# A change to a kernel

A Trainium2 kernel in Tile. Each change is traced through the code before it is run; then its result is given, and at the end why.

## The inputs

From the reference program:

~~~python
D_MODEL = 2048
BATCH = 1
SEQ = 512
DEPTH = 1
GRID_W = 64
CTX_LEN = 256
D_MIX = D_MODEL
D_S5 = D_MIX // 2
D_CONV = D_MIX - D_S5
S5_GROUP = 16
S5_GROUPS = D_S5 // S5_GROUP
S5_STATE = 64
N_DIR = 2
CONV_WIDTH = 3
D_IN = 2 * D_S5 + 4 * D_CONV
DEEPNORM_ALPHA = (2.0 * DEPTH) ** 0.25
DEEPNORM_BETA = (8.0 * DEPTH) ** -0.25
LN_EPS = 1e-6
DT_MIN = 1e-3
DT_MAX = 1e-1
kernel_name = 'hybrid_s5_shortconv_deepnorm_dit'
_drawn_inputs = setup_inputs
def setup_inputs(seed: int = 0) -> dict:
    key = jax.random.key(seed)
    ks = jax.random.split(key, 24)
    f32 = jnp.float32
    def nrm(k, shape, s):
        return s * jax.random.normal(k, shape, f32)
    s5_a = (DEPTH, N_DIR, S5_GROUPS, S5_STATE)
    s5_b = (DEPTH, N_DIR, S5_GROUPS, S5_STATE, S5_GROUP)
    s5_c = (DEPTH, N_DIR, S5_GROUPS, S5_GROUP, S5_STATE)
    n_idx = jnp.arange(S5_STATE, dtype=f32)
    return {
        'x': nrm(ks[0], (BATCH, SEQ, D_MODEL), 1.0),
        'c': nrm(ks[1], (BATCH, D_MODEL), 1.0),
        'ctx': nrm(ks[2], (BATCH, CTX_LEN, D_MODEL), 1.0),
        'c_ctx': nrm(ks[3], (D_MODEL,), 1.0),
        'w_ada': nrm(ks[4], (DEPTH, D_MODEL, 3 * D_MODEL), 0.5 * D_MODEL ** -0.5),
        'b_ada': nrm(ks[5], (DEPTH, 3 * D_MODEL), 0.02),
        'w_in': nrm(ks[6], (DEPTH, D_MODEL, D_IN), D_MODEL ** -0.5),
        's5_a_re': -0.5 + nrm(ks[7], s5_a, 0.01),
        's5_a_im': math.pi * n_idx + nrm(ks[8], s5_a, 0.01),
        's5_log_dt': jax.random.uniform(ks[9], (DEPTH, N_DIR, S5_GROUPS), f32,
                                        math.log(DT_MIN), math.log(DT_MAX)),
        's5_b_re': nrm(ks[10], s5_b, (2 * S5_GROUP) ** -0.5),
        's5_b_im': nrm(ks[11], s5_b, (2 * S5_GROUP) ** -0.5),
        's5_c_re': nrm(ks[12], s5_c, S5_STATE ** -0.5),
        's5_c_im': nrm(ks[13], s5_c, S5_STATE ** -0.5),
        's5_d': nrm(ks[14], (DEPTH, D_S5), 1.0),
        'w_glu': nrm(ks[15], (DEPTH, D_S5, D_S5), D_S5 ** -0.5),
        'b_glu': nrm(ks[16], (DEPTH, D_S5), 0.02),
        'conv_w': nrm(ks[17], (DEPTH, CONV_WIDTH, D_CONV), CONV_WIDTH ** -0.5),
        'conv_b': nrm(ks[18], (DEPTH, D_CONV), 0.02),
        'w_out': nrm(ks[19], (DEPTH, D_MIX, D_MODEL), DEEPNORM_BETA * D_MIX ** -0.5),
        'ln_g': 1.0 + nrm(ks[20], (DEPTH, D_MODEL), 0.02),
        'ln_b': nrm(ks[21], (DEPTH, D_MODEL), 0.02),
    }
def setup_inputs(seed=0):
    import zlib
    import numpy as np
    out = dict(_drawn_inputs(seed))
    spreads = {}
    factors = {'ctx': 64.0,
     'c_ctx': 64.0,
     'b_ada': 6.986,
     's5_a_re': 64.0,
     's5_a_im': 64.0,
     's5_log_dt': 64.0,
     's5_b_re': 64.0,
     's5_b_im': 64.0,
     's5_c_re': 64.0,
     's5_c_im': 64.0,
     'w_glu': 6.407,
     'b_glu': 64.0,
     'conv_b': 32.255,
     'ln_g': 8.265,
     'ln_b': 7.949}
    for name, (base, spread) in spreads.items():
        noise = np.random.default_rng([zlib.crc32(name.encode()), seed]).standard_normal(out[name].shape)
        drawn = base * np.exp(spread * noise) if base else spread * noise
        out[name] = __import__('jax').numpy.asarray(drawn.astype(out[name].dtype))
    for name, factor in factors.items():
        out[name] = (out[name] * factor).astype(out[name].dtype)
    return out
~~~

## The kernel

This version passes the check below. Parts that the changes do not touch are left out, as marked.

~~~python
import math
from contextlib import ExitStack
import concourse.bass as bass
import concourse.tile as tile
from concourse import mybir
from concourse._compat import with_exitstack
F32 = mybir.dt.float32
F32R = mybir.dt.float32r
I32 = mybir.dt.int32
AF = mybir.ActivationFunctionType
OP = mybir.AluOpType
P = 128
D = 2048
KT = 16
SEQ = 512
CTX = 256
L = 8
NCH = 64
NCX = 32
NU = NCH + NCX
NG = 64
H = 16
ALPHA = 2.0 ** 0.25
EPS = 1e-6
MAGIC = 12582912.0
class _Clock:
    def __init__(self):
        self.t = {"pe": 0.0, "dve": 0.0, "act": 0.0, "pool": 0.0, "sp": 0.0}
        self.hw = 0.0
        self.wr, self.rd, self.who = {}, {}, {}
    @staticmethod
    def key(x):
        return getattr(x, "tensor", x).name
    def ready(self, *xs):
        return max(self.wr.get(self.key(x), 0.0) for x in xs)
    def free(self, x):
        k = self.key(x)
        return max(self.wr.get(k, 0.0), self.rd.get(k, 0.0))
class _Pool:
    def __init__(self, cm, clock):
        self._cm, self._c, self._rings = cm, clock, {}
    def __enter__(self):
        self._p = self._cm.__enter__()
        return self
    def __exit__(self, *a):
        return self._cm.__exit__(*a)
    def tile(self, shape, dt, name, tag=None, bufs=1):
        t = self._p.tile(shape, dt, name=name, tag=tag or name, bufs=bufs)
        ring = self._rings.setdefault(tag or name, [])
        ring.append(t)
        if len(ring) > bufs:
            self._c.rd[self._c.key(t)] = self._c.free(ring.pop(0))
        return t
class _Timed:
    def __init__(self, engine, name, clock):
        self._e, self._n, self._c = engine, name, clock
# ... lines 57 to 109 left out
):
    nc = tc.nc
    clk = _Clock()
    ck = clk.t
    ve, ac = _Timed(nc.vector, "dve", clk), _Timed(nc.scalar, "act", clk)
    pe, gp, sp = _Timed(nc.tensor, "pe", clk), _Timed(nc.gpsimd, "pool", clk), _Timed(nc.sync, "sp", clk)
    def pool(**k):
        return _Pool(tc.tile_pool(**k), clk)
    base = ctx.enter_context(pool(name="base", bufs=1))
    dram = ctx.enter_context(tc.tile_pool(name="dram", bufs=1, space=bass.MemoryType.DRAM))
    rest = pool(name="rest", bufs=1, side="right")
    prm = rest.__enter__()
    ctx.enter_context(tc.manual_schedule())
    Ud = dram.tile([8, L, P, NU], F32, name="Ud")
    Kd = dram.tile([8, 2, P, 15 * H], F32, name="Kd")
    Gd = dram.tile([8, P, 8, NCH], F32, name="Gd")
    Zd = dram.tile([8, P, SEQ], F32, name="Zd")
    Od = dram.tile([8, P, SEQ], F32, name="Od")
# ... lines 128 to 130 left out
    def slot(name, dt=F32):
        return base.tile([P, SEQ], dt, name=name, tag="hk", bufs=32)
    def cslot(name, dt=F32):
        return hcp.tile([P, CTX], dt, name=name, tag="hc", bufs=32)
    ident = base.tile([P, P], F32, name="ident")
    sel = base.tile([P, 2], F32, name="sel")
    selb = base.tile([P, P], F32, name="selb")
    cs = base.tile([P, KT, 32], F32, name="cs")
    ss = base.tile([P, 8, 4, 2], F32, name="ss")
    bss = base.tile([P, 8, 4], F32, name="bss")
    cvw = base.tile([P, 8, 3], F32, name="cvw")
    cvb = base.tile([P, 8], F32, name="cvb")
    bgl = base.tile([P, 8], F32, name="bgl")
    def tt(out, a, b, op, e=None):
        (e or ve).tensor_tensor(out, a, b, op=op)
    LA, SA = 7, 2
    raws, his = {}, {}
    items = []
    def add(src, consume):
        items.append((src, consume))
    st = {"load": 0, "split": 0, "pos": 0}
    def load():
        j = st["load"]
        r = base.tile([P, 512], F32, name="raw", tag="raw", bufs=5)
        sp.dma_start(r, items[j][0])
        raws[j] = r
        st["load"] += 1
    def ahead(i):
        while st["load"] < min(i + LA + 1, len(items)) or st["split"] < min(i + SA + 1, len(items)):
            if st["split"] < min(i + SA + 1, st["load"]):
                j = st["split"]
                hi = base.tile([P, 512], F32R, name="whi", tag="whi", bufs=3)
                lo = base.tile([P, 512], F32R, name="wlo", tag="wlo", bufs=3)
                r = raws.pop(j)
                ac.activation(hi, r, AF.Copy)
                tt(lo, r, hi.bitcast(F32), OP.subtract)
                his[j] = (hi, lo)
# ... lines 168 to 170 left out
    gens, pend = [], []
    def later(t, fn):
        pend.append((t, fn))
    def bg(slack=0.3):
        while True:
            moved = False
            for e in list(pend):
                if e[0] <= ck["pe"]:
                    pend.remove(e)
                    e[1]()
                    moved = True
            for g in list(gens):
                if ck["dve"] >= ck["pe"] + slack:
                    return
                try:
                    if next(g) != "stall":
                        moved = True
                        break
                except StopIteration:
                    gens.remove(g)
                    moved = True
                    break
            if not moved:
                return
    def until(cond):
        while not cond():
            yield "stall"
    def drain():
        while gens or pend:
            ck["pe"] += 0.5
            bg()
    def run_items(upto):
        while st["pos"] < upto:
            i = st["pos"]
            ahead(i)
            items[i][1](*his.pop(i))
            st["pos"] += 1
            bg()
    PW = prm.tile([P, 2, L, NG], F32, name="PW")
    MW = prm.tile([P, 2, 2, NG], F32, name="MW")
    MC = prm.tile([P, 2, 2, NG], F32, name="MC")
    MT = [prm.tile([P, 2, 2, NG], F32, name=f"MT{i}") for i in range(5)]
    dsk = prm.tile([P, NG], F32, name="dsk")
    def make_m(m, z):
        ve.tensor_copy(m[:, 0, 0], z[:, 0])
        ve.tensor_copy(m[:, 0, 1], z[:, 0])
        ve.tensor_copy(m[:, 1, 0], z[:, 1])
        ve.tensor_scalar(m[:, 1, 1], z[:, 1], -1.0, None, op0=OP.mult)
    def bc(ap, n):
        return ap.unsqueeze(1).to_broadcast([ap.shape[0], n] + list(ap.shape[1:]))
    def cmul(o, m, z, tmp):
        tt(tmp, m, bc(z, 2), OP.mult)
        tt(o, tmp[:, 0], tmp[:, 1, ::-1], OP.add)
    def s5_params(hp):
        lam = hp.tile([P, 3, NG], F32, name="lam")
        sp.dma_start(lam, lam_in)
        sp.dma_start(dsk, dsk_in)
        are, aim, ldt = lam[:, 0], lam[:, 1], lam[:, 2]
        n = 0
        def tmp():
            nonlocal n
            n += 1
            return hp.tile([P, NG], F32, name=f"pt{n}", tag="pt", bufs=22)
        def ts(o, a, s1, s2, o1, o2=None):
            if o2 is None:
                ve.tensor_scalar(o, a, s1, None, op0=o1)
            else:
                ve.tensor_scalar(o, a, s1, s2, op0=o1, op1=o2)
        def stt(o, a, s, b, o1, o2):
            ve.scalar_tensor_tensor(o, a, s, b, op0=o1, op1=o2)
        def rnd(o, a, mul, off):
            ts(o, a, mul, off, OP.mult, OP.add)
            ts(o, o, MAGIC, None, OP.add)
            ts(o, o, MAGIC, None, OP.subtract)
        def exp(o, v):
            xc, k, r, y, m = tmp(), tmp(), tmp(), tmp(), tmp()
            ki = hp.tile([P, NG], I32, name=f"ki{n}", tag="ki", bufs=2)
# ... lines 248 to 250 left out
            stt(r, k, 2.12194440e-4, r, OP.mult, OP.add)
            ts(y, r, 1.9875691500e-4, None, OP.mult)
            for cf in (1.3981999507e-3, 8.3334519073e-3, 4.1665795894e-2, 1.6666665459e-1, 0.5, 1.0):
                stt(y, y, cf, r, OP.add, OP.mult)
            ts(y, y, 1.0, None, OP.add)
            ts(k, k, 127.0, 8388608.0, OP.add, OP.mult)
            ve.tensor_copy(ki, k)
            tt(y, y, ki.bitcast(F32), OP.mult)
            ts(m, v, -87.0, None, OP.is_ge)
            tt(o, y, m, OP.mult)
        dt, e, th = tmp(), tmp(), tmp()
# ... lines 262 to 281 left out
        stt(c, c, -0.5, z, OP.add, OP.mult)
        ts(c, c, 1.0, None, OP.add)
        yield 0
        k2, k4, m1, m2, m3, sn, cn = (tmp() for _ in range(7))
# ... lines 286 to 304 left out
        pw = [hp.tile([P, 2, NG], F32, name=f"pw{i}", tag="pw", bufs=3) for i in range(3)]
        t4 = hp.tile([P, 2, 2, NG], F32, name="pt4")
        a1 = hp.tile([P, 2, NG], F32, name="a1")
        cf = hp.tile([P, 2, NG], F32, name="cf")
        tt(a1[:, 0], e, cn, OP.mult)
        tt(a1[:, 1], e, sn, OP.mult)
        M1 = hp.tile([P, 2, 2, NG], F32, name="M1")
# ... lines 312 to 351 left out
    def head():
        with pool(name="head", bufs=1) as hp, \
                pool(name="hps", bufs=1, space=bass.MemoryType.PSUM) as ps:
            c2 = hp.tile([P, KT, 2], F32, name="c2")
            sp.dma_start(c2, c2_in)
            jp = hp.tile([P, 512], I32, name="jp", tag="part")[:, :P]
# ... lines 358 to 368 left out
            def load_x(q):
                t = hp.tile([P, D], F32, name="xt", tag="wa", bufs=7)
                sp.dma_start(t, x_in[q * P:(q + 1) * P] if q < 4 else ctx_in[(q - 4) * P:(q - 3) * P])
                xt[q] = t
            def load_ada(jj, kq):
                t = hp.tile([P, D], F32, name="wa", tag="wa", bufs=7)
                gp.dma_start(t, wada_ss[jj, kq])
                return t.rearrange("p (k c) -> p k c", k=4)
            epst = hp.tile([P, 1], F32, name="epst")
# ... lines 378 to 382 left out
            def ada_ahead(n):
                nonlocal nload
                while nload < min(n, len(order)):
                    wa[order[nload]] = load_ada(*order[nload])
                    nload += 1
# ... lines 388 to 390 left out
            acc = [ps.tile([P, 512], F32, name=f"acc{i}") for i in range(6)]
            aps = ps.tile([P, 512], F32, name="aps")
            cps = ps.tile([P, 512], F32, name="cps")
            for k in range(KT):
                if k < 14:
                    xl[k], xc[k] = slot("xl"), cslot("xc")
                else:
                    xl[k] = hp.tile([P, SEQ], F32, name=f"xl{k}")
                    xc[k] = hp.tile([P, CTX], F32, name=f"xc{k}")
            sts, rss = {}, {}
            def stats(q):
                stt = hp.tile([P, 4, 6], F32, name="bst", tag="bst", bufs=2)
                mv = hp.tile([P, 2], F32, name="mv", tag="mv", bufs=3)
                for f in range(4):
                    ve.bn_stats(stt[:, f], xt[q][:, f * 512:(f + 1) * 512])
                    yield
                ve.bn_aggr(mv, stt)
                sts[q] = mv
                rss[q] = rstd_a(hp, mv[:, 1:2], epst)
                yield
            def norm(q):
                t = xt[q]
                yield from rstd_b(rss[q], sts[q][:, 1:2])
                ve.tensor_scalar(t, t, sts[q][:, 0:1], rss[q][:, 3:4], op0=OP.subtract, op1=OP.mult)
            def turn(q):
                t = xt[q]
                for k4 in range(4):
                    b = acc[(4 * q + k4) % 6]
                    for k in range(4):
                        kk = k4 * 4 + k
                        pe.transpose(b[:, k * P:(k + 1) * P], t[:, kk * P:(kk + 1) * P], ident)
                    for k in range(4):
                        kk = k4 * 4 + k
                        dst = xl[kk][:, q * P:(q + 1) * P] if q < 4 else xc[kk][:, (q - 4) * P:(q - 3) * P]
                        ac.activation(dst, b[:, k * P:(k + 1) * P], AF.Copy)
            def ada(jj, kq):
                w = wa.pop((jj, kq))
                for j in range(4):
                    pe.matmul(aps[32 * j:32 * j + 32], cs[:, kq * 4 + j], w[:, j], start=kq == 0, stop=kq == 3)
                ada_ahead(jj * 4 + kq + 8)
# ... lines 431 to 452 left out
            def do_k(k, whi, wlo, ms):
                lh, ll, ch, cl = hhi[k], hlo[k], chi[k], clo[k]
                for m in ms:
                    wh, wl = whi[:, m * P:(m + 1) * P], wlo[:, m * P:(m + 1) * P]
                    la = acc[m]
                    ca = acc[4 + m // 2][:, (m % 2) * 256:(m % 2) * 256 + 256]
                    for n_, (w, a, b) in enumerate(((wh, lh, ch), (wh, ll, cl), (wl, lh, ch))):
                        first, last = k == 0 and n_ == 0, k == KT - 1 and n_ == 2
                        pe.matmul(la, w, a, start=first, stop=last)
                        pe.matmul(ca, w, b, start=first and m % 2 == 0, stop=last and m % 2 == 1,
                                  skip_group_check=True)
            hbox["do_k"] = do_k
            def combine(jj):
                part = hp.tile([P, 512], F32, name="part", tag="part")
                ac.activation(part, aps, AF.Copy)
                for f in range(4):
                    pe.matmul(cps[:, 2 * f:2 * f + 2], part[:, f * P:(f + 1) * P], sel, start=True, stop=True)
                s = ss[:, jj]
                tt(s, cps[:, 0:8].rearrange("p (f m) -> p f m", f=4),
                   bss[:, jj].unsqueeze(2).to_broadcast([P, 4, 2]), OP.add)
                ve.tensor_scalar(s[:, 2:4], s[:, 2:4], 1.0, None, op0=OP.add)
            def modulate(k):
                jj, f = divmod(k, 2)
                hhi[k], hlo[k] = slot("hhi", F32R), slot("hlo", F32R)
                chi[k], clo[k] = cslot("chi", F32R), cslot("clo", F32R)
                for m, x, hi, lo in ((0, xl, hhi, hlo), (1, xc, chi, clo)):
                    sh, sc = ss[:, jj, f, m:m + 1], ss[:, jj, 2 + f, m:m + 1]
                    ac.activation(hi[k], x[k], AF.Identity, scale=sc, bias=sh)
                    ve.tensor_scalar(x[k], x[k], sc, sh, op0=OP.mult, op1=OP.add)
                    tt(lo[k], x[k], hi[k].bitcast(F32), OP.subtract)
            halves = [(k, ms) for k in range(KT) for ms in ((0, 1), (2, 3))]
            pos = 0
            def half():
                nonlocal pos
                k, ms = halves[pos]
                ahead(k)
                do_k(k, *his[k], ms)
                pos += 1
                if ms[0] == 2:
                    his.pop(k)
                    st["pos"] += 1
                bg()
# ... lines 495 to 507 left out
            for m in range(4):
                put_u(m, acc[m], acc[4 + m // 2][:, (m % 2) * 256:(m % 2) * 256 + 256],
                      hp.tile([P, D], F32, name="ut", tag="wa", bufs=7))
    def rstd_a(pool, var, epst):
        sd = pool.tile([P, 4], F32, name="sd", tag="sd", bufs=3)
        ac.activation(sd[:, 0:1], var, AF.Sqrt, bias=epst)
        return sd
    def rstd_b(sd, var):
        ve.reciprocal(sd[:, 1:2], sd[:, 0:1])
        yield
        ve.tensor_scalar(sd[:, 2:3], var, EPS, sd[:, 1:2], op0=OP.add, op1=OP.mult)
        yield
        tt(sd[:, 2:3], sd[:, 2:3], sd[:, 1:2], OP.mult)
        yield
        ve.tensor_scalar(sd[:, 2:3], sd[:, 2:3], -0.5, 1.5, op0=OP.mult, op1=OP.add)
        yield
        tt(sd[:, 3:4], sd[:, 2:3], sd[:, 1:2], OP.mult)
        yield
    def put_u(m, lat, cx, t):
        t = t[:, :L * NU].rearrange("p (s c) -> p s c", s=L)
        ac.activation(t[:, :, 0:NCH], lat.rearrange("p (s c) -> p s c", s=L), AF.Copy)
        ve.tensor_copy(t[:, :, NCH:NU], cx.rearrange("p (s c) -> p s c", s=L))
        ac.dma_start(Ud[m].rearrange("s p c -> p s c"), t)
    hbox, OB = {}, {}
    for k in range(KT):
        add(w_u[k], None)
    for m in range(4, 8):
        box = {}
        for pc in range(4):
            def f(whi, wlo, m=m, pc=pc, box=box):
                if pc == 0:
                    box["l"], box["c"] = bank(), bank()
                mm3(box["l"], whi, wlo, pc * 4, 4, hhi, hlo, KT)
                mm3(box["c"][:, :CTX], whi, wlo, pc * 4, 4, chi, clo, KT)
                if pc == 3:
                    put_u(m, box["l"], box["c"][:, :CTX], cvp.tile([P, L * NU], F32, name="ut", tag="cvs"))
            add(w_m[m - 4, pc], f)
    def conv_items(i, idx):
        box = {}
        def fin(w, ps):
            if w == 0:
                v = cvp.tile([P, 512], F32, name="cvv", tag="cvv", bufs=2)
                ac.activation(v, ps, AF.Copy)
                box["v"] = v
            elif w == 1:
                s = cvp.tile([P, L * NU], F32, name="cvs", tag="cvs")[:, 0:640].rearrange("p (b c) -> p b c", c=NCH)
                box["s"] = s
                tt(s[:, 1:9], ps.rearrange("p (s c) -> p s c", s=L), box["v"].rearrange("p (s c) -> p s c", s=L), OP.mult)
                b0 = s[:, 0].rearrange("p (r c) -> p r c", c=8)
                b9 = s[:, 9].rearrange("p (r c) -> p r c", c=8)
                b1 = s[:, 1].rearrange("p (r c) -> p r c", c=8)
                b8 = s[:, 8].rearrange("p (r c) -> p r c", c=8)
                gp.memset(b0[:, :, 0:1], 0.0)
                gp.memset(b9[:, :, 7:8], 0.0)
                gp.tensor_copy(b0[:, :, 1:8], b8[:, :, 0:7])
                gp.tensor_copy(b9[:, :, 0:7], b1[:, :, 1:8])
                cv = cvp.tile([P, 512], F32, name="cvt", tag="cvt", bufs=2)
                box["cv"] = cv
                c3 = cv.rearrange("p (s c) -> p s c", s=L)
                ac.activation(c3, s[:, 1:9], AF.Identity, scale=cvw[:, i, 1:2], bias=cvb[:, i:i + 1])
                ve.scalar_tensor_tensor(c3, s[:, 0:8], cvw[:, i, 0:1], c3, op0=OP.mult, op1=OP.add)
                ve.scalar_tensor_tensor(c3, s[:, 2:10], cvw[:, i, 2:3], c3, op0=OP.mult, op1=OP.add)
            elif w == 2:
                tt(box["cv"], ps, box["cv"], OP.mult)
            else:
                z = cvp.tile([P, 512], F32, name="cvv", tag="cvv", bufs=2)
                ac.activation(z, ps, AF.Silu)
                cv = box["cv"]
                tt(cv, cv, z, OP.mult)
                later(clk.ready(cv), lambda: sp.dma_start(Od[i], cv))
        for w in range(4):
            for pc in range(4):
                def f(whi, wlo, w=w, pc=pc):
                    if pc == 0:
                        box["p"] = bank()
                    mm3(box["p"], whi, wlo, pc * 4, 4, hhi, hlo, KT)
                    if pc == 3:
                        fin(w, box["p"])
                add(w_m[idx + w, pc], f)
    for i in range(8):
        conv_items(i, 4 + 4 * i)
    box_z, box_g = {}, {}
    def z_items(m):
        for pc in range(4):
            def f(whi, wlo, pc=pc):
                if pc == 0:
                    box_z[m] = bank()
                mm3(box_z[m], whi, wlo, pc * 4, 4, hhi, hlo, KT)
                if pc == 3:
                    z = cvp.tile([P, 512], F32, name="cvv", tag="cvv", bufs=2)
                    ac.activation(z, box_z[m], AF.Silu)
                    later(clk.ready(z), lambda: sp.dma_start(Zd[m], z))
            add(w_m[36 + m, pc], f)
    def glu_items(m):
        for pc in range(2):
            def f(whi, wlo, pc=pc):
                if pc == 0:
                    box_g[m] = bank()
                    for n in ((0, 1) if m == 0 else (m + 1,) if m < 7 else ()):
                        OB["load_z"](n)
                    OB["load_oc"](m)
                mm3(box_g[m], whi, wlo, pc * 4, 4, OB["Ghi"], OB["Glo"], 8)
                if pc == 1:
                    sg = cvp.tile([P, 512], F32, name="cvt", tag="cvt", bufs=2)
                    ac.activation(sg, box_g[m], AF.Sigmoid, bias=bgl[:, m:m + 1])
                    t = cvp.tile([P, 512], F32, name="cvv", tag="cvv", bufs=2)
                    tt(t, OB["Ghi"][m].bitcast(F32), OB["Glo"][m].bitcast(F32), OP.add)
                    tt(t, t, sg, OP.mult)
                    tt(t, t, OB["zs"].pop(m), OP.mult)
                    ac.activation(OB["OSh"][m], t, AF.Copy)
                    tt(OB["OSl"][m], t, OB["OSh"][m].bitcast(F32), OP.subtract)
            add(w_glu[m, pc], f)
    for m in range(6):
# ... lines 621 to 628 left out
    for b, qs in passes:
        box = {}
        for k in range(KT):
            def f(whi, wlo, k=k, b=b, qs=qs, box=box):
                if k < 8:
                    oh, ol = OB["OSh"][k], OB["OSl"][k]
                else:
                    oh, ol = OB["OCh"][k - 8], OB["OCl"][k - 8]
                for q in qs:
                    if k == 0:
                        box[q] = bank(("mm", "bg")[b % 2])
                    c = slice(q * P, (q + 1) * P)
                    pe.matmul(box[q], oh[:, c], whi, start=k == 0, stop=False, skip_group_check=True)
                    pe.matmul(box[q], oh[:, c], wlo, start=False, stop=False, skip_group_check=True)
                    pe.matmul(box[q], ol[:, c], whi, start=False, stop=k == KT - 1, skip_group_check=True)
                if b == 0 and k < 8:
                    OB["oc_split"](k)
                if k == KT - 1 and b < 3:
                    OB["need_gate"](b + 1)
                if b < 3 and k % 2:
                    n = 8 * b + k // 2
                    OB["load_r"](n) if n < 16 else OB["load_ln"](n - 16)
                if k == KT - 1:
                    for q in qs:
                        gens.append(OB['epi'](q, b, box[q]))
                        if b == 3:
                            gens.append(OB['final'](q))
            add(w_out[b, k], f)
    head()
    cvp = ctx.enter_context(pool(name="cvp", bufs=1))
    mps = ctx.enter_context(pool(name="mps", bufs=1, space=bass.MemoryType.PSUM, reuse_waits="tile"))
    def mm3(o, whi, wlo, k0, nk, hi, lo, kt):
        for j in range(nk):
            k = k0 + j
            wh, wl = whi[:, j * P:(j + 1) * P], wlo[:, j * P:(j + 1) * P]
            for n_, (w, a) in enumerate(((wh, hi), (wh, lo), (wl, hi))):
                pe.matmul(o, w, a[k], start=k == 0 and n_ == 0, stop=k == kt - 1 and n_ == 2, skip_group_check=True)
    def bank(tag="mm", bufs=4):
        return mps.tile([P, 512], F32, name=tag, tag=tag, bufs=bufs)
# ... lines 668 to 670 left out
    drain()
    pp_cm.__exit__(None, None, None)
    hc_cm.__exit__(None, None, None)
    v_cm = pool(name="vst", bufs=1, side="right")
    V = v_cm.__enter__().tile([P, 65, 2, NG], F32, name="vst")
    s5_cm = pool(name="s5", bufs=1, side="right")
    s5 = s5_cm.__enter__()
    def flat(name, tag, n, bufs=1, size=None):
        return s5.tile([P, size or n], F32, name=name, tag=tag, bufs=bufs)[:, :n]
    def b_bar(i, raw, mul):
        t4 = flat("bt4", "t2", 512, size=1024).rearrange("p (w r g h) -> p w r g h", w=2, r=2, g=8)
        b4 = s5.tile([P, 2, 8, H], F32, name="bb", tag="bb")
        cmul4(b4, mul, raw, t4, i)
        return b4
    def cmul4(o, m, z, t4, i):
        for w in range(2):
            tt(t4[:, w], m[:, w, :, 8 * i:8 * i + 8].unsqueeze(3).to_broadcast([P, 2, 8, H]), z, OP.mult)
        tt(o, t4[:, 0], t4[:, 1, ::-1], OP.add)
    def load_uu(i):
        u = s5.tile([P, 8, NU], F32, name="uu", tag="uu", bufs=2)
        gp.dma_start(u, Ud[i].rearrange("s (h g) c -> (s h) g c", g=8))
        return u
    def load_par(src, i, nm):
        t = s5.tile([P, 2, 8, H], F32, name=nm, tag=nm, bufs=2 if nm == "cr" else 1)
        gp.dma_start(t, src[:, i])
        return t
    def outer(i, zr, zi, tabs, conj, rev):
        def pw(r):
            a = PW[:, r, ::-1, 8 * i:8 * i + 8] if rev else PW[:, r, :, 8 * i:8 * i + 8]
            return a.rearrange("p s g -> p g s").unsqueeze(3).to_broadcast([P, 8, L, H])
        def zz(z):
            return z.unsqueeze(2).to_broadcast([P, 8, L, H])
        orr, oi, t1, t2 = tabs
        tt(orr, pw(0), zz(zr), OP.mult)
        yield 0
        tt(t1, pw(1), zz(zi), OP.mult)
        yield 0
        tt(orr, orr, t1, OP.subtract)
        yield 0
        tt(oi, pw(0), zz(zi), OP.mult)
        yield 0
        tt(t1, pw(1), zz(zr), OP.mult)
        yield 0
        if conj:
            ve.scalar_tensor_tensor(oi, oi, -1.0, t1, op0=OP.mult, op1=OP.subtract)
        else:
            tt(oi, oi, t1, OP.add)
        yield 0
    def tab(nm, tag):
        return flat(nm, tag, 1024).rearrange("p (g s h) -> p g s h", g=8, s=L)
    t_done, w_done, k_done, y_done = set(), set(), set(), set()
    marks = {"tree": 1e9, "scan": False}
    def phase_w():
        uu = {0: load_uu(0)}
        br = {0: load_par(bt_in, 0, "br")}
        wts = {}
        def turn(i, wr, wi):
            pbs = []
            for q in range(4):
                pb = bank("bg", 4)
                for g in range(2):
                    for r, w in enumerate((wr, wi)):
                        pe.transpose(pb[:, (2 * g + r) * P:(2 * g + r + 1) * P],
                                     w[:, 2 * q + g].rearrange("p s h -> p (s h)"), ident)
                pbs.append(pb)
            later(ck["pe"], lambda: t_done.add(i))
            later(clk.ready(*pbs), lambda: turn_out(i, pbs))
        def turn_out(i, pbs):
            wt = [flat("wt", t, 1024).rearrange("p (g c) -> p g c", g=8) for t in ("t8a", "t8b")]
            for q, pb in enumerate(pbs):
                p4 = pb.rearrange("p (g r c) -> p r g c", g=2, r=2)
                for r in range(2):
                    ac.activation(wt[r][:, 2 * q:2 * q + 2], p4[:, r], AF.Copy)
            wts[i] = wt
            later(clk.ready(*wt, uu[i]), lambda: states(i))
        def states(i):
            u, wt = uu.pop(i), wts.pop(i)
            pbs = []
            for q in range(4):
                pb = bank("bg", 4)
                p4 = pb[:, 0:4 * NU].rearrange("p (g r c) -> p g r c", g=2, r=2)
                for g in range(2):
                    for r in range(2):
                        pe.matmul(p4[:, g, r], wt[r][:, 2 * q + g], u[:, 2 * q + g], start=g + r == 0, stop=g + r == 2,
                                  skip_group_check=True)
                pbs.append(p4)
            w_done.add(i)
            later(clk.ready(*pbs), lambda: states_out(i, pbs))
        def states_out(i, pbs):
            cv = flat("cv", f"q{i % 2}", 512, size=1024).rearrange("p (c r g) -> p c r g", r=2, g=8)
            for q, p4 in enumerate(pbs):
                g0 = 8 * i + 2 * q
                vo = V[:, 1:65, :, g0:g0 + 2].rearrange("p c r g -> p g r c")
                co = cv[:, :, :, 2 * q:2 * q + 2].rearrange("p c r g -> p g r c")
                ac.activation(vo[0:64], p4[0:64, :, :, 0:NCH], AF.Copy)
                ac.activation(vo[64:128, :, :, ::-1], p4[64:128, :, :, 0:NCH], AF.Copy)
                ac.activation(co[0:64], p4[0:64, :, :, NCH:NU], AF.Copy)
                ac.activation(co[64:128, :, :, ::-1], p4[64:128, :, :, NCH:NU], AF.Copy)
            n = NCX
            cur = cv
            lv = 0
            while n > 1:
                n //= 2
                t1 = flat("ct1", "q2", 16 * n, size=512).rearrange("p (c r g) -> p c r g", r=2, g=8)
                t2 = flat("ct2", "q3", 16 * n, size=512).rearrange("p (c r g) -> p c r g", r=2, g=8)
                e4 = cur.rearrange("p (c two) r g -> p two c r g", two=2)
                m = MT[lv][:, :, :, 8 * i:8 * i + 8]
# ... lines 778 to 790 left out
        for i in range(8):
# ... lines 792 to 795 left out
            if i > 1:
                yield from until(lambda: i - 2 in t_done)
            wr, wi, t1 = tab("wr", "t0" if i % 2 else "t9a"), tab("wi", "t1" if i % 2 else "t9b"), tab("tm", "t2")
            yield from outer(i, b4[:, 0], b4[:, 1], (wr, wi, t1, None), False, False)
            if i > 0:
                yield from until(lambda: i - 1 in w_done)
            if i + 1 < 8:
                uu[i + 1] = load_uu(i + 1)
            later(clk.ready(wr, wi), lambda i=i, wr=wr, wi=wi: turn(i, wr, wi))
            yield 0
    def phase_scan():
        yield from until(lambda: ck["pe"] > marks["tree"])
        for c in range(64):
            ts = []
            for hf in range(2):
                g = slice(32 * hf, 32 * hf + 32)
                t4 = s5.tile([P, 2, 2, 32], F32, name=f"sc{hf}", tag=f"sc{hf}", bufs=2)
                tt(t4, MT[0][:, :, :, g], bc(V[:, c, :, g], 2), OP.mult)
                ts.append((t4, g))
            for t4, g in ts:
                tt(t4[:, 0], t4[:, 0], V[:, c + 1, :, g], OP.add)
            for t4, g in ts:
                tt(V[:, c + 1, :, g], t4[:, 0], t4[:, 1, ::-1], OP.add)
            yield 0
        marks["scan"] = True
    def phase_y():
        yield from until(lambda: ck["pe"] > marks["tree"])
        br, cr = {}, {}
        def prefetch(i):
            br[i] = load_par(bt_in, i, "br")
            cr[i] = load_par(ct_in, i, "cr")
        prefetch(0)
        bfw = []
        for i in range(2):
            bfw.append([s5.tile([P, 272], F32, name=f"{nm}{i}", tag=f"{nm}{i}") for nm in ("bf", "bw")])
            for t in bfw[i]:
                gp.memset(t, 0.0)
        yield 0
        def kern(i, vr, vi, bf, bw):
            kp = bank("bg", 4)
            k5 = kp[:, 0:480].rearrange("p (q c) -> p q c", q=2)
            for q in range(2):
                for r, v in enumerate((vr, vi)):
                    for part in range(2):
                        for j in range(4):
                            g = 4 * q + j
                            c0 = r * 128 + g * H
                            rows = slice(32 * j, 32 * j + 32)
                            vt = v[:, g].rearrange("p s h -> p (s h)")
                            lw, o = ((bf, k5[rows, q, 112:240]), (bw, k5[rows, q, 0:128]))[part]
                            pe.matmul(o, lw[:, c0:c0 + 32], vt, start=q + r + part == 0,
                                      stop=q == 1 and r == 1 and part == 1, skip_group_check=True)
            later(ck["pe"], lambda: k_done.add(i))
            later(clk.ready(k5), lambda: kern_out(i, k5, vr, vi))
        def kern_out(i, k5, vr, vi):
            ks = flat("ks", "q2", 480, size=512).rearrange("p (q c) -> p q c", q=2)
            ac.activation(ks, k5, AF.Copy)
            ac.dma_start(Kd[i].rearrange("q p c -> p q c"), ks)
            later(clk.ready(Kd), lambda: gens.insert(0, kern_in(i, vr, vi)))
        def kern_in(i, vr, vi):
            if i > 1:
                yield from until(lambda: i - 2 in y_done)
            yield from until(lambda: marks["scan"])
            tl = flat("tt", "q0" if i % 2 else "q5", 1024).rearrange("p (g c) -> p g c", g=8)
            uu = load_uu(i)
            for s in range(L):
                (gp, sp)[s % 2].dma_start(tl[16 * s:16 * s + 16], Kd[i].rearrange("q (j h) c -> h (q j) c", h=32)[0:H, :, (7 - s) * H:(7 - s) * H + P])
            hxx = flat("hxx", "q1", 1024).rearrange("p (r g c) -> p r g c", r=2, g=8)
            gs = slice(8 * i, 8 * i + 8)
            for r in range(2):
                ac.activation(hxx[0:64, r], V[0:64, 0:64, r, gs].rearrange("p c g -> p g c"), AF.Copy)
                ac.activation(hxx[64:128, r, :, ::-1], V[64:128, 0:64, r, gs].rearrange("p c g -> p g c"), AF.Copy)
            later(clk.ready(tl, uu, hxx), lambda: outp(i, vr, vi, tl, uu, hxx))
        def outp(i, vr, vi, tl, uu, hxx):
            yp = bank("bg", 4)
            y3 = yp.rearrange("p (g c) -> p g c", g=8)
            for g in range(8):
                for r, v in enumerate((vr, vi)):
                    pe.matmul(y3[:, g], v[:, g].rearrange("p s h -> p (s h)"), hxx[:, r, g], start=g + r == 0,
                              stop=False, skip_group_check=True)
            for g in range(8):
                pe.matmul(y3[:, g], tl[:, g], uu[:, g, 0:NCH], start=False, stop=g == 7, skip_group_check=True)
            ud = flat("ud", "q3", 512).rearrange("p (g c) -> p g c", g=8)
            tt(ud, uu[:, :, 0:NCH], dsk[:, 8 * i:8 * i + 8].unsqueeze(2).to_broadcast([P, 8, NCH]), OP.mult, gp)
            later(ck["pe"], lambda: y_done.add(i))
            def fin():
                tt(ud, y3, ud, OP.add)
                ac.activation(ud, ud, AF.Gelu_apprx_tanh)
                ac.dma_start(Gd[i], ud)
            later(clk.ready(yp, ud), fin)
        for i in range(8):
            if i > 1:
                yield from until(lambda: i - 2 in k_done)
            b4 = b_bar(i, br.pop(i), MC)
            bf, bw = bfw[i % 2]
            ve.tensor_copy(bf[0:64, 0:256], b4[0:64].rearrange("p r g h -> p (r g h)"))
            ve.tensor_copy(bw[64:128, 0:256], b4[64:128].rearrange("p r g h -> p (r g h)"))
            c4 = cr.pop(i)
            if i + 1 < 8:
                prefetch(i + 1)
            yield 0
            if i > 2:
                yield from until(lambda: i - 3 in y_done)
            vr, vi = (tab(n, t) for n, t in zip(("vr", "vi"), (("t8a", "t8b"), ("t0", "t1"), ("t9a", "t9b"))[i % 3]))
            t1 = tab("tm", "t2")
            yield from outer(i, c4[:, 0], c4[:, 1], (vr, vi, t1, None), True, True)
            later(clk.ready(vr, vi, bf, bw), lambda i=i, vr=vr, vi=vi, bf=bf, bw=bw: kern(i, vr, vi, bf, bw))
            yield 0
        yield from until(lambda: 7 in y_done)
    gens.extend([phase_w(), phase_scan(), phase_y()])
    run_items(n_conv_a)
    drain()
    s5_cm.__exit__(None, None, None)
    v_cm.__exit__(None, None, None)
    rest.__exit__(None, None, None)
    ep = ctx.enter_context(pool(name="ep", bufs=1, side="right"))
    OSh = [ep.tile([P, SEQ], F32R, name=f"OSh{i}") for i in range(8)]
    OSl = [ep.tile([P, SEQ], F32R, name=f"OSl{i}") for i in range(8)]
    gate = ep.tile([P, D], F32, name="gate")
    def gslot(name):
        return ep.tile([P, SEQ], F32R, name=name, tag="gs", bufs=16)
    Ghi, Glo = {}, {}
    sp.dma_start(gate, bass.AP(tensor=b_g.tensor, offset=b_g.offset, ap=[[0, P], [1, D]]))
    def g_load():
        ts = {}
        def ld(i):
            t = ep.tile([P, SEQ], F32, name="graw", tag="graw", bufs=2)
            sp.dma_start(t, Gd[i].rearrange("(t h) g c -> (h g) t c", t=L))
            ts[i] = (t, clk.ready(t))
        ld(0)
        ld(1)
        yield 0
        for i in range(8):
            t, when = ts[i]
            yield from until(lambda: ck["pe"] > when)
            Ghi[i], Glo[i] = gslot("ghi"), gslot("glo")
            ac.activation(Ghi[i], t, AF.Copy)
            tt(Glo[i], t, Ghi[i].bitcast(F32), OP.subtract)
            if i + 2 < 8:
                ld(i + 2)
            yield 0
    gate_done = set()
    def gate_bg():
        ws = {}
        def ld(n):
            if n < 16:
                ws[n] = ep.tile([P, 4, 512], F32, name="gw", tag="gw", bufs=2)
                sp.dma_start(ws[n], wada_g[n // 4, n % 4])
        ld(0)
        for b in range(4):
            tag = "mm" if b == 2 else "bg"
            if b > 0:
                yield from until(lambda: len(items) - st["pos"] <= 16 * (6 - b))
            pg = None
            for kq in range(4):
                n = 4 * b + kq
                ld(n + 1)
                w = ws.pop(n)
                when = clk.ready(w)
                yield from until(lambda: ck["pe"] >= when)
                if kq == 0:
                    pg = bank(tag)
                for j in range(4):
                    pe.matmul(pg[32 * j:32 * j + 32], cs[:, kq * 4 + j], w[:, j], start=kq == 0, stop=kq == 3)
            part = ep.tile([P, 512], F32, name="gpart", tag="gpart")
            ac.activation(part, pg, AF.Copy)
            when = clk.ready(part)
            yield from until(lambda: ck["pe"] >= when)
            pb = bank(tag)
            pe.matmul(pb, selb, part, start=True, stop=True)
            when = clk.ready(pb)
            yield from until(lambda: ck["pe"] >= when)
            tt(gate[:, b * 512:(b + 1) * 512], pb, gate[:, b * 512:(b + 1) * 512], OP.add)
            gate_done.add(b)
            yield 0
    def need_gate(b):
        while b not in gate_done:
            ck["pe"] += 0.5
            bg(99.0)
    zs, OC = {}, {}
    def load_z(m):
        zs[m] = ep.tile([P, SEQ], F32, name="zs", tag="zs", bufs=2)
        sp.dma_start(zs[m], Zd[m])
    def load_oc(m):
        OC[m] = slot("oc")
        sp.dma_start(OC[m], Od[m])
    OB.update(load_z=load_z, load_oc=load_oc, zs=zs, need_gate=need_gate, Ghi=Ghi, Glo=Glo, OSh=OSh, OSl=OSl)
    gens.extend([g_load(), gate_bg()])
    OCh, OCl = {}, {}
    def oc_split(i):
        OCh[i], OCl[i] = gslot("och"), gslot("ocl")
        ac.activation(OCh[i], OC[i], AF.Copy)
        tt(OCl[i], OC[i], OCh[i].bitcast(F32), OP.subtract)
    run_items(n_in - 1)
# ... lines 990 to 992 left out
    def load_r(n):
        b, q = divmod(n, 4)
        R[q, b] = slot("res")
        sp.dma_start(R[q, b], x_in[q * P:(q + 1) * P, b * 512:(b + 1) * 512])
    def load_ln(n):
        lst, src = ((lg, ln_g), (lb, ln_b))[n % 2]
        b = n // 2
        t = slot("lnp")
        sp.dma_start(t, bass.AP(tensor=src.tensor, offset=src.offset + b * 512, ap=[[0, P], [1, 512]]))
        lst.append(t)
    bst = cvp.tile([P, 4, 4, 6], F32, name="obst")
    epst = cvp.tile([P, 1], F32, name="oeps")
    ve.memset(epst, EPS)
    def epi(q, b, ps):
        sl = slice(b * 512, (b + 1) * 512)
        t = cvp.tile([P, 512], F32, name="ept", tag="cvt", bufs=2)
        tt(t, ps, gate[:, sl], OP.mult)
        yield 0
        ve.scalar_tensor_tensor(R[q, b], R[q, b], ALPHA, t, op0=OP.mult, op1=OP.add)
        ve.bn_stats(bst[:, q, b], R[q, b])
        yield 0
    def final(q):
        mv = cvp.tile([P, 2], F32, name="omv", tag="omv", bufs=2)
# ... lines 1016 to 1021 left out
        nb = cvp.tile([P, 1], F32, name="onb", tag="onb", bufs=2)
        ve.scalar_tensor_tensor(nb, mv[:, 0:1], -1.0, rs, op0=OP.mult, op1=OP.mult)
        yield 0
        for b in (3, 0, 1, 2) if q > 1 else range(4):
            r = R[q, b]
            if q < 2 or b == 3:
                ac.activation(r, r, AF.Identity, scale=rs, bias=nb)
                tt(r, r, lg[b], OP.mult, ve if q < 2 else gp)
                tt(r, r, lb[b], OP.add, gp)
            else:
                ve.scalar_tensor_tensor(r, r, mv[:, 0:1], lg[b], op0=OP.subtract, op1=OP.mult)
                ve.scalar_tensor_tensor(r, r, rs, lb[b], op0=OP.mult, op1=OP.add)
            sp.dma_start(out[q * P:(q + 1) * P, b * 512:(b + 1) * 512], r)
            yield 0
    OB.update(epi=epi, final=final, OCh=OCh, OCl=OCl, oc_split=oc_split, load_r=load_r, load_ln=load_ln)
    run_items(len(items))
    drain()
def _layout(inputs):
    import numpy as np
    g = {k: np.asarray(v) for k, v in inputs.items()}
    asc = np.ascontiguousarray
    def wtile(w, n):
        k, m = w.shape
        return asc(w.reshape(k // (P * n), n, P, m // P, P).transpose(3, 0, 2, 1, 4)).reshape(m // P, k // (P * n), P, n * P)
    w_ada, b_ada = g["w_ada"][0], g["b_ada"][0]
    w_in = g["w_in"][0]
    ada4 = w_ada.reshape(4, 4, P, 3, 8, 256)
    sscat = asc(ada4[:, :, :, 0:2].transpose(4, 0, 2, 1, 3, 5)).reshape(8, 4, P, 4, 512)
    gsc = asc(w_ada.reshape(4, 4, P, 3, 4, 512)[:, :, :, 2].transpose(3, 0, 2, 1, 4))
    def hg(a, axis):
        a = np.moveaxis(a, axis, -1)
        a = a.reshape(a.shape[:-1] + (8, 8, H)).swapaxes(-1, -2).reshape(a.shape)
        return np.moveaxis(a, -1, axis)
    w_us = hg(w_in[:, 0:1024], 1)
    cols = [w_us[:, 512:1024]]
# ... lines 1057 to 1059 left out
    cols.append(hg(w_in[:, 1024:2048], 1))
    w_m = wtile(np.concatenate(cols, axis=1), 4)
    lam = np.stack([
        g["s5_a_re"][0].transpose(0, 2, 1).reshape(P, NG),
        g["s5_a_im"][0].transpose(0, 2, 1).reshape(P, NG),
        np.broadcast_to(g["s5_log_dt"][0][:, None, :], (2, 64, NG)).reshape(P, NG),
    ], axis=1)
    def bpar(re, im, perm):
        t = np.stack([re[0], im[0]]).transpose(perm)
        return asc(t.reshape(P, 2, 8, 8, H).transpose(0, 2, 1, 3, 4))
    dsk = np.broadcast_to(g["s5_d"][0].reshape(NG, H).T[None], (L, H, NG)).reshape(P, NG)
    b_ss = b_ada.reshape(3, 8, 2, P)[0:2].transpose(3, 1, 0, 2).reshape(P, 8, 4)
    return {
        "x": asc(g["x"][0].reshape(NCH, L, D).transpose(1, 0, 2)).reshape(SEQ, D),
        "ctx": asc(g["ctx"][0].reshape(NCX, L, D).transpose(1, 0, 2)).reshape(CTX, D),
        "c2": asc(np.stack([g["c"][0].reshape(KT, P).T, g["c_ctx"].reshape(KT, P).T], axis=2)),
        "wada_ss": sscat,
        "wada_g": gsc,
        "b_ss": asc(b_ss),
        "b_g": asc(b_ada[2 * D:]),
        "w_u": asc(w_us[:, 0:512]).reshape(KT, P, 512),
        "w_m": w_m,
        "w_glu": wtile(hg(hg(g["w_glu"][0], 0), 1), 4),
        "w_out": asc(np.concatenate([hg(g["w_out"][0][0:1024], 0), g["w_out"][0][1024:]], axis=0).reshape(KT, P, 4, 512).transpose(2, 0, 1, 3)),
        "cv_w": asc(g["conv_w"][0].reshape(3, 8, P).transpose(2, 1, 0)),
        "cv_b": asc(g["conv_b"][0].reshape(8, P).T),
        "b_glu": asc(hg(g["b_glu"][0], 0).reshape(8, P).T),
        "lam": asc(lam),
        "bt": bpar(g["s5_b_re"], g["s5_b_im"], (1, 3, 0, 2, 4)),
        "ct": bpar(g["s5_c_re"], g["s5_c_im"], (1, 4, 0, 2, 3)),
        "dsk": asc(dsk),
        "ln_g": asc(g["ln_g"][0]),
        "ln_b": asc(g["ln_b"][0]),
    }
def kernel(**inputs):
    import numpy as np
    import concourse.bacc as _bacc
    import concourse.tile as _tile
    from concourse import mybir as _mybir
    from concourse.bass_utils import run_bass_kernel_spmd as _run
    nc = _bacc.Bacc("TRN2", target_bir_lowering=False, num_devices=1)
    arrays, args = {}, []
    for name, a in _layout(inputs).items():
        arrays[f"in_{name}_dram"] = a
        args.append(nc.dram_tensor(f"in_{name}_dram", a.shape, _mybir.dt.from_np(a.dtype), kind="ExternalInput").ap())
    args.append(nc.dram_tensor("out_0_dram", (SEQ, D), _mybir.dt.float32, kind="ExternalOutput").ap())
    with _tile.TileContext(nc) as tc:
        tile_hybrid_s5_shortconv(tc, *args)
    r = _run(nc, [arrays], core_ids=[0])
    y = np.asarray(r.results[0]["out_0_dram"])
    return np.ascontiguousarray(y.reshape(L, NCH, D).transpose(1, 0, 2)).reshape(1, SEQ, D)
~~~

## The check

Each version is built for the chip and then run in the instruction-level simulator with its race detector on. The run must end, and the outputs must be finite and agree with the reference within bounds. A version can fail by a data race, a semaphore race, a deadlock, NaN or inf, wrong values, a read of memory that it has not written, or a refusal by the build. The simulator fills memory that was never written with NaN and refuses most reads of bytes that still belong to an earlier tile. Tile gives a tile its slot at its first write; tiles of one tag take their slots in the order in which the code first writes them, while other ready work may be reordered; a deadlock over slots is found when the kernel is built.

## Change 1, to the kernel above

~~~diff
--- before.py
+++ after.py
@@ -197,6 +197,10 @@
             yield "stall"
     def drain():
         while gens or pend:
+            ck["pe"] += 0.5
+            bg()
+    def need(cond):
+        while not cond():
             ck["pe"] += 0.5
             bg()
     def run_items(upto):
@@ -603,6 +607,8 @@
             def f(whi, wlo, pc=pc):
                 if pc == 0:
                     box_g[m] = bank()
+                    if m == 0:
+                        need(lambda: 7 in OB["Glo"])
                     for n in ((0, 1) if m == 0 else (m + 1,) if m < 7 else ()):
                         OB["load_z"](n)
                     OB["load_oc"](m)
@@ -718,7 +724,7 @@
         yield 0
     def tab(nm, tag):
         return flat(nm, tag, 1024).rearrange("p (g s h) -> p g s h", g=8, s=L)
-    t_done, w_done, k_done, y_done = set(), set(), set(), set()
+    t_done, w_done, k_done, y_done, g_done = set(), set(), set(), set(), set()
     marks = {"tree": 1e9, "scan": False}
     def phase_w():
         uu = {0: load_uu(0)}
@@ -868,20 +874,29 @@
             later(clk.ready(tl, uu, hxx), lambda: outp(i, vr, vi, tl, uu, hxx))
         def outp(i, vr, vi, tl, uu, hxx):
             yp = bank("bg", 4)
+            for g in range(8):
+                o = yp[64 * (g % 2):64 * (g % 2) + 64, 128 * (g // 2):128 * (g // 2) + 128]
+                ops = [(hxx[:, r, g], v[:, g].rearrange("p s h -> p (s h)")) for r, v in enumerate((vr, vi))]
+                for n, (w, a) in enumerate(ops + [(uu[:, g, 0:NCH], tl[:, g])]):
+                    pe.matmul(o, w, a, start=g < 2 and n == 0, stop=g > 5 and n == 2, skip_group_check=True)
+            later(clk.ready(yp), lambda: y_out(i, yp, uu))
+            later(ck["pe"], lambda: y_done.add(i))
+        def y_out(i, yp, uu):
+            ys = flat("ys", "q2", 512)
+            ac.activation(ys, yp, AF.Copy)
+            later(clk.ready(ys), lambda: y_turn(i, ys, uu))
+        def y_turn(i, ys, uu):
+            yp = bank("bg", 4)
             y3 = yp.rearrange("p (g c) -> p g c", g=8)
-            for g in range(8):
-                for r, v in enumerate((vr, vi)):
-                    pe.matmul(y3[:, g], v[:, g].rearrange("p s h -> p (s h)"), hxx[:, r, g], start=g + r == 0,
-                              stop=False, skip_group_check=True)
-            for g in range(8):
-                pe.matmul(y3[:, g], tl[:, g], uu[:, g, 0:NCH], start=False, stop=g == 7, skip_group_check=True)
+            for q in range(4):
+                pe.transpose(yp[:, q * P:(q + 1) * P], ys[:, q * P:(q + 1) * P], ident)
             ud = flat("ud", "q3", 512).rearrange("p (g c) -> p g c", g=8)
             tt(ud, uu[:, :, 0:NCH], dsk[:, 8 * i:8 * i + 8].unsqueeze(2).to_broadcast([P, 8, NCH]), OP.mult, gp)
-            later(ck["pe"], lambda: y_done.add(i))
             def fin():
                 tt(ud, y3, ud, OP.add)
                 ac.activation(ud, ud, AF.Gelu_apprx_tanh)
                 ac.dma_start(Gd[i], ud)
+                g_done.add(i)
             later(clk.ready(yp, ud), fin)
         for i in range(8):
             if i > 1:
@@ -901,7 +916,7 @@
             yield from outer(i, c4[:, 0], c4[:, 1], (vr, vi, t1, None), True, True)
             later(clk.ready(vr, vi, bf, bw), lambda i=i, vr=vr, vi=vi, bf=bf, bw=bw: kern(i, vr, vi, bf, bw))
             yield 0
-        yield from until(lambda: 7 in y_done)
+        yield from until(lambda: 7 in g_done)
     gens.extend([phase_w(), phase_scan(), phase_y()])
     run_items(n_conv_a)
     drain()
@@ -969,9 +984,7 @@
             gate_done.add(b)
             yield 0
     def need_gate(b):
-        while b not in gate_done:
-            ck["pe"] += 0.5
-            bg(99.0)
+        need(lambda: b in gate_done)
     zs, OC = {}, {}
     def load_z(m):
         zs[m] = ep.tile([P, SEQ], F32, name="zs", tag="zs", bufs=2)
~~~

### Trace

1. The hunks in diff order.
- `need(cond)` is new: it adds 0.5 to `ck["pe"]` and calls `bg()` until the condition holds.
- `glu_items`: for m == 0 and pc == 0, `need(lambda: 7 in OB["Glo"])` follows `bank()`.
- `g_done` is a new set.
- `outp`: stationary and moving operands are exchanged. The result goes to `yp[64*(g%2):..., 128*(g//2):...]` of one "bg" bank.
- `y_out`: copies `yp` to `ys`, tag "q2", 512 floats, one buffer.
- `y_turn`: takes a second "bg" bank for four transposes. The Pool multiply `ud = uu * dsk` (tag "q3") moves here.
- `y_done.add(i)` stays registered in `outp`. `g_done.add(i)` is in `fin`, and `phase_y` ends on `7 in g_done`.
- `need_gate` now uses `need`, so its slack is 0.3 and no longer 99.0.

2. Shapes of the new products. `hxx[:, r, g]` is [128, 64] and `v[:, g]` flattened is [128, 128], so out is [64, 128]. `uu[:, g, 0:NCH]` is [128, 64] and `tl[:, g]` is [128, 128], giving the same [64, 128]. The old product was `tl.T @ uu`; the new one is `uu.T @ tl`, its transpose. For g=0 the output is partitions 0:64, columns 0:128. For g=3 it is 64:128, 128:256. For g=7 it is 64:128, 384:512. Start partitions 0 and 64 are legal column tiles, all operands are fp32 in SBUF, and the output fills exactly one 2 KiB bank.

3. Do the start flags lose a partial sum? `start=g < 2 and n == 0` is true at g=0 (quadrants 0 and 1) and g=1 (quadrants 2 and 3). The Trainium skill's PSUM page says that a first matmul clears the bits of the bank over the quadrants it writes. So g=1 does not touch g=0's quadrants. g=2 n=0 finds columns 128:256 clear in quadrants 0 and 1 and overwrites, then n=1 and n=2 add. g=7 behaves likewise. Closed by disjoint quadrants and columns.

4. Does the transpose put data back where `y3` expects it? In `ys`, chunk q has partition 64*(g%2)+c and column (s h), with g = 2q + g%2. The transpose puts (s h) on partitions and column q*128 + 64*(g%2) + c = 64*g + c. `y3[:, g, c]` is column 64*g + c. This agrees with `ud` and with the `Gd` layout. `ident` is [P, P] fp32 and the output is fp32. Values are right if the program runs.

5. Tag "q2": users are `ct1` (before the tree mark), `ks` (written by ACT, then sent at once by an ACT DMA) and now `ys`. A `ks` write emitted between a `ys` write and its transposes waits on PE. PE reaches those transposes unless something ahead of them needs ACT work that lies behind `ks`. `y_turn` takes a "bg" bank, whose slot was used by an earlier tile of that tag. That would have to be the very `k5` awaiting evacuation to close a ring. This is possible only with an unusual interleaving, so it is not the leading concern.

6. Tag "uu", `bufs=2`. Before, the last reader of `uu(i)`, the Pool `tt(ud, uu[:, :, 0:NCH], ..., gp)`, was emitted inside `outp(i)`, ahead of `later(ck["pe"], lambda: y_done.add(i))`. The gate `until(lambda: i - 2 in y_done)` in `kern_in` therefore placed `load_uu(i)` behind that read. Now the read sits in `y_turn(i)`, while `y_done` is still registered in `outp(i)`. Can `load_uu(i+2)` be emitted before `y_turn(i)`?

7. Hand run for i=0. After the scan, `phase_y` can build tables 0, 1 and 2, since the tab gate is `i > 2`. `gens.insert(0, kern_in(...))` puts each kern_in at the front. kern_in(0) and kern_in(1) load `uu(0)` and `uu(1)`, one per slot. kern_in(2) likely stalls on `0 in y_done`.
   When `outp(0)` runs, pend gains `y_out` at `clk.ready(yp)` and `y_done` at the current `ck["pe"]`. At the next sweep of pend, `y_done.add(0)` fires, because its time is already met. `y_turn(0)` needs first `y_out(0)`, then `clk.ready(ys)`, which is the end of an ACT copy of 512 columns that itself follows `yp`. That time is later than the `ck["pe"]` that released `y_done`.
   The same `bg` then visits `gens`. kern_in(2) is at or near the front and resumes, provided DVE is not 0.3 ahead. DVE has little queued here, since `phase_y` at i=3 waits for the same `0 in y_done`.

8. What kern_in(2) emits: `uu = load_uu(i)`, that is `gp.dma_start(u, Ud[i]...)`, on the Pool queue. "uu" has two slots. With first writes in the order uu(0), uu(1), uu(2), the third likely takes the slot of uu(0). So the tile to be released here is likely uu(0), as in step 6's pairing. Its readers are the matmuls of `outp(0)` and the Pool multiply of `y_turn(0)`.
   For kern_in(3), gated on `1 in y_done`, the slot is likely that of uu(1).

9. Middle trip in steady order, i=4: `outp(4)` gives `y_done(4)` at once. kern_in(6), if waiting, emits `gp.dma_start` for uu(6) into the slot of uu(4). Then comes `y_turn(4)`, which emits the Pool multiply reading uu(4). On Pool, the DMA must wait for uu(4) to be released. That release needs the multiply behind it on the same queue.
   `tc.manual_schedule()` is in force and each helper emits in clock order, so nothing printed moves the multiply forward. The Trainium skill's DMA page says that a semaphore wait of a DMA happens on the issuing sequencer before dispatch. Under `tc.manual_schedule()` the DMA that waits for its slot also holds up everything written behind it on Pool while the kernel is built. That is a cycle over a slot.

10. Is any trip certain? The window is open six times, for kern_in(2) to kern_in(7). Each needs kern_in to reach its gate before `y_turn` emits the multiply. `phase_y` table i+3 waits on `y_done(i)`, so the tables run up to two groups ahead and kern_in(i+2) is commonly the one that waits. Only a DVE clock more than 0.3 ahead at every trip would close all six windows. `__getattr__` and `cost` are left out, so exact times are not formed.

11. The same early `y_done` also frees table reuse (`i - 3 in y_done`) and `tl`. The last reads of those are `outp` matmuls, already emitted, so those gates remain sound. `hxx` likewise ends in `outp`.

12. `ud`, tag "q3", one buffer: Pool writes it in `y_turn(i)`, and DVE, ACT and the DMA read it in `fin`. y_turn(i+1) ahead of fin(i) would make Pool wait on DVE and ACT work that likely does not sit behind Pool's wait. No new ring shows there.

13. `need` in the glu item: `g_load` fills `Glo` 0 to 7 from `gslot` with 16 buffers. `ck["pe"]` grows by 0.5 each turn, so the DVE slack passes and the loop ends. `need_gate` with slack 0.3 also ends, for the same reason. `7 in g_done` puts `Gd[7]` ahead of the exit of the s5 pool, and `drain()` also empties pend.

14. Weighing: the arithmetic, PSUM flags and layout hold. The fault met first is the Pool slot cycle on "uu", between `load_uu` released by an early `y_done` and the multiply moved into `y_turn`. It is very likely on at least one trip and would be found when the kernel is built. The forecast is a deadlock. The remaining doubt is the hidden clock costs, which could order every `y_turn` first.

Verdict before the run: it deadlocks (chance of passing: 14 in 100).

### Result

The version deadlocked.

~~~text
DeadlockException: Deadlock detected!
Tile uu_5995 (needed by I-5996, InstDMACopy from kernel.py::102) is waiting for a slot of tag 'uu' (without tag= or offset=, a tile's tag is its name) of pool 's5' (bufs=2); all of that tag's slots are held by uu_5700, uu_5977.
Tile hxx_6005 (needed by I-6006, InstActivation from kernel.py::102) is waiting for a slot of tag 'q1' of pool 's5' (bufs=1); all of that tag's slots are held by hxx_5987.
Tile raw_6018 (needed by I-6019, InstDMACopy from kernel.py::102) is waiting for a slot of tag 'raw' (without tag= or offset=, a tile's tag is its name) of pool 'base' (bufs=5); all of that tag's slots are held by raw_5802, raw_5822, raw_5887, raw_5915, raw_5937.
If the tiles on a line above must be live at the same time, raise bufs= for their tag or give some of them another tag.
  line 1119, in kernel: with _tile.TileContext(nc) as tc:
~~~

## Trying a fix

Steps 6 and 9 found it: `y_done` fires before `y_turn` emits the Pool read of `uu`. The DMA I-5996 for uu_5995 then waits for both slots, uu_5700 and uu_5977, ahead of that likely missing read. The hxx_6005 and raw_6018 lines likely follow from the stall.

~~~diff
--- before.py
+++ after.py
@@ -881,5 +881,4 @@
                     pe.matmul(o, w, a, start=g < 2 and n == 0, stop=g > 5 and n == 2, skip_group_check=True)
             later(clk.ready(yp), lambda: y_out(i, yp, uu))
-            later(ck["pe"], lambda: y_done.add(i))
         def y_out(i, yp, uu):
             ys = flat("ys", "q2", 512)
@@ -893,4 +892,5 @@
             ud = flat("ud", "q3", 512).rearrange("p (g c) -> p g c", g=8)
             tt(ud, uu[:, :, 0:NCH], dsk[:, 8 * i:8 * i + 8].unsqueeze(2).to_broadcast([P, 8, NCH]), OP.mult, gp)
+            later(ck["pe"], lambda: y_done.add(i))
             def fin():
                 tt(ud, y3, ud, OP.add)
~~~

With `y_done` registered behind the multiply, the `i - 2 in y_done` gate again puts `load_uu(i)` after every read of the older `uu`. Tables and `tl` are freed later, which is safe. No space is added. The remaining risk is a second ring: single buffers `q1`, `q2` and `q3` with ACT splits or Pool memsets between two groups that start close together. The closed cycle weighs more. Chance of passing: 71 in 100.

The patched version passed the check.

The pass confirms steps 6 and 9: `y_done` registered behind the Pool multiply cures the fault for the check; the patched version was not run on a chip. I-5996 needs only one slot and not both, as the try had it; the message says that both were held, and it does not name the read that was missing. That `hxx` and `raw` followed from the stall fits, though their link was not shown, and the moved flag also delays the writes of `hxx`. The exchanged operands and transposes stay. Given up is overlap: `kern_in(i+2)` and the tables under `i - 3 in y_done` now wait for `y_turn`, though `vr` and `vi` are last read in `outp`.

## Why change 1 failed

When all slots of a tag are taken, a load that needs one must be emitted after the last read of a tile that holds one, where that read is on the same in-order queue or depends on work behind the load. Under `tc.manual_schedule()` Pool keeps the order of emission; the rule comes from the code and the message. Before the change the multiply stood in `outp`, ahead of the line that registers `y_done`, so the gate in `kern_in` covered it.

On a chip. The build stops while the instructions are being ordered, so no program exists and nothing reaches a chip.

The trace in hindsight. Steps 6 and 9 decided it, and the patched version bears them out, since it moves only the place where `y_done` is registered. Steps 7, 8 and 10 rested on unprinted clock costs and a guessed order of the `kern_in` calls; the result settles that the window opened at least once, not at which group. Step 10 was wrong that only a DVE clock more than 0.3 ahead could close the windows: a `kern_in(i+2)` that reaches its gate after `y_turn(i)` closes its own window too. The trace did not predict the stalled `hxx` and `raw` tiles. The possible rings of steps 5 and 12 over "q2" and "q3" did not close in the patched version, whose order passed; for other clock costs they stay unsettled.

To carry over. When the last read of a ring-buffered tile moves into a later callback under a manual schedule, check that the flag admitting the next load moves with it, above all when load and read share an in-order queue.
